# A change to a kernel

A Trainium2 kernel in raw Bass. Each change is traced through the code before it is run; then its result is given, and at the end why.

## The inputs

From the reference program:

~~~python
D_MODEL = 1024
BATCH = 1
SEQ = 1024
DEPTH = 1
DEC_BATCH = 8
DEC_SEQ = 4
PAST_LEN = 4096
PAGE_SIZE = 128
MIX = D_MODEL
DA_HEADS = 4
DA_QK = 64
DA_V = 2 * DA_QK
DA_W = DA_HEADS * DA_V
HG_HEADS = 4
HG_K = 128
HG_V = 128
HG_W = HG_HEADS * HG_V
HG_CHUNK = 16
N_BUCKETS = 32
MAX_DISTANCE = 128
Q_BLOCK = 128
N_GROUPS = 4
EXPERTS_PER_GROUP = 4
N_EXPERTS = N_GROUPS * EXPERTS_PER_GROUP
D_EXPERT = 256
EPS = 1e-6
SPLITS = (DA_HEADS * 2 * DA_QK, DA_HEADS * 2 * DA_QK, DA_W,
          HG_HEADS * HG_K, HG_HEADS * HG_K, HG_W, HG_W)
IN_TOTAL = sum(SPLITS)
kernel_name = 'hybrid_diffattn_hgrn2_hmoe_step'
~~~

The reference program's inputs, by name, type and shape:

~~~text
x_prompt: float32 [1, 1024, 1024]
x_sample: float32 [8, 4, 1024]
cache_k: float32 [1, 320, 128, 4, 128]
cache_v: float32 [1, 320, 128, 4, 128]
state_hgrn: float32 [1, 8, 4, 128, 128]
page_table: int32 [8, 32]
norm1_w: float32 [1, 1024]
w_in: float32 [1, 1024, 3584]
rel_bias: float32 [32, 4]
lambda_q1: float32 [1, 64]
lambda_k1: float32 [1, 64]
lambda_q2: float32 [1, 64]
lambda_k2: float32 [1, 64]
da_subln_w: float32 [1, 128]
hg_lb_logits: float32 [2, 512]
hg_norm_w: float32 [1, 128]
w_out: float32 [1, 1024, 1024]
norm2_w: float32 [1, 1024]
router_g_w: float32 [1, 1024, 4]
router_g_b: float32 [1, 4]
router_e_w: float32 [1, 1024, 16]
router_e_b: float32 [1, 16]
expert_w1: float32 [1, 16, 1024, 256]
expert_w3: float32 [1, 16, 1024, 256]
expert_w2: float32 [1, 16, 256, 1024]
final_norm_w: float32 [1024]
~~~

## The kernel

This version passes the check below. Parts that the changes do not touch are left out, as marked.

~~~python
import math
from contextlib import ExitStack
import numpy as np
import concourse.bass as bass
from concourse import mybir
F32 = mybir.dt.float32
I32 = mybir.dt.int32
U32 = mybir.dt.uint32
ALU = mybir.AluOpType
ACT = mybir.ActivationFunctionType
AX = mybir.AxisListType.X
ds = bass.ds
P = 128
D = 1024
KC = D // P
SEQ = 1024
NB, NT = 8, 4
SMP = NB * NT
TOK = SEQ + SMP
TILES = SEQ // P + 1
ROWS = [P] * (SEQ // P) + [SMP]
H = 4
QK = 64
HW = H * P
PAGES = 32
COLS = H * 2 * NT
NE, NG, EG, FF = 16, 4, 4, 256
CAP = 32
# ... lines 29 to 31 left out
NLEV = len(LEVELS)
BUCKETS = 32
EPS = 1e-6
NEG = -1e30
LAM_INIT = 0.8 - 0.6 * math.exp(-0.3 * 0)
CP = {}
def constants():
# ... lines 39 to 76 left out
    small = sum(x.shape[1] for x in parts)
# ... lines 78 to 80 left out
class Chain:
    def __init__(self, eng, sem):
        self.eng, self.sem, self.n, self.base = eng, sem, 0, 0
    def step(self, ins):
        ins.then_inc(self.sem, 1)
        self.n += 1
    def wait(self):
        self.eng.wait_ge(self.sem, self.base + self.n)
# ... lines 89 to 94 left out
def build(nc, x_prompt, x_sample, cache_k, cache_v, state_hgrn, page_table,
# ... lines 96 to 103 left out
    ye_d = nc.dram_tensor("expert_scratch", (CAP * P, D), F32, kind="Internal").ap()
# ... lines 105 to 122 left out
    with ExitStack() as ctx:
# ... lines 124 to 127 left out
        def sem(name):
            if name not in sems:
                sems[name] = nc.alloc_semaphore(name=name + part[0])
            return sems[name]
        arena = sb("arena", 8448 + 13056 + 21888 + 6144)
        at = [0]
        def take(cols, start=None):
            if start is None:
                start = at[0]
                at[0] += cols
            return arena[:, start:start + cols]
        A0 = 0
        hT = take(KC * TOK)
        B0 = at[0]
# ... lines 142 to 146 left out
        W0 = at[0]
        wring = [take(2048) for _ in range(2)]
        at[0] += 2048
        mixT = take(KC * TOK, A0)
        x_all = take(TILES * D, C0)
        knat = [take(HW, W0 + 4096), take(HW, W0 + 4096 + HW)]
        N0 = B0 + 2 * H * TOK
        X = [take(TOK, N0), take(TOK, N0 + TOK)]
        S = take(9 * P, N0 + 2 * TOK)
# ... lines 156 to 158 left out
        AT = take(1024, W0 + 4096)
        KdN = take(1024, W0 + 5120)
        KdM = take(NB * P, W0 + 5120)
        S0 = take(NB * P, W0 + 4096)
# ... lines 163 to 165 left out
        oN = take(H * SEQ, W0)
        osq_p = take(SEQ, W0 + H * SEQ)
# ... lines 168 to 170 left out
        R0 = C0 + 11264
        RING = 16
        ring = take(RING * HW, R0)
        kt = [take(8 * HW, C0), take(8 * HW, C0 + 8 * HW)]
        z = take(PAGES * 32 + SMP, W0)
        PT = take(9 * P, W0 + 1056)
        o_all = take(NB * P, W0 + 3232)
        qx, kn, qcur = (take(HW, R0 + RING * HW + HW * i) for i in range(3))
        o_sel = take(P, W0 + 4768)
        o16 = take(NB * P, W0 + 4896)
        osq = take(NB * P, W0)
        vnew = v_nat[0:SMP, 8 * HW:9 * HW]
        wout = take(KC * D, B0)
# ... lines 184 to 190 stand in the diff
        he = [take(FF, B0 + 4 * D), take(FF, B0 + 4 * D + 256)]
# ... lines 192 to 200 stand in the diff
            return tab[0:rows, a:a + n]
        ident = cst("ident")
        ones = sb("ones", P)[:, :]
        small = sb("small", 768)
        sat = [0]
        def sm(n, dt=F32):
            a = small[:, sat[0]:sat[0] + n]
            sat[0] += n
            return a if dt == F32 else a.bitcast(dt)
        n1w, n2w, lbT, omlb = sm(KC), sm(KC), sm(H), sm(H)
        lg0, lg1 = sm(H), sm(H)
        daw, hgw = sm(1), sm(1)
        ss, rstd = sm(TILES), sm(TILES)
        ss2, rstd2 = sm(TILES * H), sm(TILES * H)
        lamv, lamp, nlam = sm(4), sm(2), sm(1)
# ... lines 216 to 222 stand in the diff
        oms = sm(NB)
        ptab = sb("ptab", NB * PAGES, I32, 1)
        rbias = sm(20)
        wr = sb("wr", KC * 20)
# ... lines 227 to 232 left out
        lgall, gpad = rt(TILES * 20), rt(TILES * 8)
        g8, gi, e8, ei = rt(8), rt(8, U32), rt(8), rt(8, U32)
        gidx, v12, i12 = rt(TILES), rt(TILES * 2), rt(TILES * 2)
        gate1, gate2, ptop = rt(TILES), rt(TILES), rt(TILES)
        gexp = rt(TILES * 4)
        slotf, slot_i, row_i, row_j = rt(2 * TILES), rt(2 * TILES, I32), rt(2 * TILES, I32), rt(2 * TILES, I32)
# ... lines 239 to 242 left out
        ids_sb = take(CAP * 16, R0 + 6144).bitcast(I32)
        payload = take(TILES * 16, R0 + 6656).bitcast(I32)
        lm = take(TILES * 16, R0 + 6800)
        oh1, oh2, Mx, cum, rk = (take(TILES * 16, W0 + 4 * D + 144 * i) for i in range(5))
        cmp = take(CAP * 16, W0 + 4 * D + 720)
# ... lines 248 to 250 left out
        for kind, dst, c0 in (("T", hqT, HQ0), ("T", gT, HF0), ("N", hi, HI0), ("G", gate, GA0),
                              ("T", qT, Q0), ("T", kT, K0), ("N", v_nat, V0)):
            for half in range(2):
                slots.append((kind, dst, c0 + half * 256, half))
        items = []
        for s, (kind, dst, c0, half) in enumerate(slots):
            if kind == "T":
                items += [(s, kind, dst, half, c, n) for c in range(2) for n in range(3)]
            else:
                items += [(s, kind, dst, half, i, 0) for i in range(TILES)]
# ... lines 261 to 273 left out
        def head3(a, n, **kw):
            return a.rearrange("p (a b) -> p a b", b=n)
# ... lines 276 to 289 left out
        def _(sp):
# ... lines 291 to 293 left out
            sp.dma_start(x_all[0:SMP, 8 * D:9 * D], xs_v).then_inc(sem("x_in4"), 16)
            sp.dma_start(oh, table[:, SMALL:]).then_inc(sem("oh_in"), 16)
            def weights(s):
# ... lines 297 to 299 left out
                sp.dma_start(head3(wring[s % 2], 256), win_v[:, :, c0:c0 + 256]).then_inc(sem(f"w_in{s % 2}"), 16)
# ... lines 301 to 306 left out
            for h in range(H):
                base_h = h * P * 384
                rows_h = slice(32 * h, 32 * h + 32)
                for q4 in range(4):
                    for m in range(2):
                        r4 = slice(32 * h + 8 * q4 + 4 * m, 32 * h + 8 * q4 + 4 * m + 4)
                        sp.dma_start(blast[r4, :], bass.AP(tensor=band_d.tensor, offset=base_h + 127 + 32 * q4, ap=[[383, NT], [1, SMP]])).then_inc(sem("dbias"), 16)
                        sp.dma_start(bias4[r4, :], bass.AP(tensor=band_d.tensor, offset=base_h + 255 + 40 * q4, ap=[[383, NT], [1, NT]])).then_inc(sem("dbias"), 16)
                with nc.allow_non_contiguous_dma("one value a partition"):
                    sp.dma_start(farc[rows_h, :], bass.AP(tensor=band_d.tensor, offset=base_h, ap=[[384, 32], [1, 1]])).then_inc(sem("dbias"), 16)
            for s in range(4, 10):
                weights(s)
            for h in range(H):
                sp.wait_ge(sem("s0_free"), h + 1)
                sp.dma_start(head3(S0, P), st_v[h]).then_inc(sem("s0_in"), 16)
# ... lines 322 to 324 left out
                sp.dma_start(so_v[h], head3(S0, P)).then_inc(sem("snew_out"), 16)
# ... lines 326 to 333 left out
            for i in range(TILES):
                sp.wait_ge(sem("knat_ready"), i + 1)
                dst = ks_v if i == TILES - 1 else kp_v[:, i, :]
                sp.dma_start(dst, knat[i % 2][0:ROWS[i], :]).then_inc(sem(f"knat_out{i % 2}"), 16)
            sp.wait_ge(sem("ev_N"), upto["N"][-1])
            sp.dma_start(vp_v, head3(v_nat, HW)[:, 0:8, :]).then_inc(sem("out"), 16)
# ... lines 340 to 363 left out
            def values(b, last_one=False):
# ... lines 365 to 373 left out
                def put(j, src):
                    g, q4 = j // 4 % 4, j % 4
                    dst = ring[32 * q4:32 * q4 + 32, g * 4 * HW:(g + 1) * 4 * HW].rearrange("p (i d) -> p i d", i=4)
                    sp.dma_start(dst, src.rearrange("(i b) d -> b i d", b=32)).then_inc(sem(f"page{j % RING}"), 16)
# ... lines 378 to 383 left out
            sp.wait_ge(sem("prompt_done"), 1)
            sp.dma_start(head3(wout, D), wout_v).then_inc(sem("wout_in"), 16)
            sp.wait_ge(sem("wout_in"), 16)
            sp.wait_ge(sem("out"), 32)
# ... lines 388 to 394 stand in the diff
            nc.gpsimd.memset(head3(reset[:, 0:SEQ], P)[:, :, 0:1], 0.0).then_inc(sem("pool"), 1)
            nc.gpsimd.memset(head3(reset[:, SEQ:TOK], NT)[:, :, 0:1], 0.0).then_inc(sem("pool"), 1)
            phase_end(pool, 1)
            nc.gpsimd.memset(qcur, 0.0).then_inc(sem("qx"), 1)
            for j in range(4):
                for i in range(4):
                    pool.wait_ge(sem("qx"), 5 * j + i + 1)
                    nc.gpsimd.tensor_copy(qx[32 * i:32 * i + 32, :].rearrange("p (b h j t) -> p h j b t", b=NB, h=H, j=4)[:, :, j, :, :],
                                          head3(qT[32 * j:32 * j + 32, :], TOK)[:, :, SEQ:TOK].rearrange("p h (b t) -> p h b t", t=NT)).then_inc(sem("qx"), 1)
                pool.wait_ge(sem("qx"), 5 * j + 5)
                nc.gpsimd.tensor_copy(kn[0:32, :].rearrange("p (h j w) -> p h j w", h=H, j=4)[:, :, j, :],
                                      head3(kT[32 * j:32 * j + 32, :], TOK)[:, :, SEQ:TOK]).then_inc(sem("qx"), 1)
        @block.scalar
        def _(act):
            ch = Chain(act, sem("act"))
            act.dma_start(tab[:, :], table[:, 0:SMALL]).then_inc(sem("tab"), 16)
            act.wait_ge(sem("small0"), 1)
# ... lines 412 to 422 left out
            for dst, src in loads:
                with nc.allow_non_contiguous_dma("one column a partition"):
                    act.dma_start(dst, src).then_inc(sem("vecs"), 16)
            assert 16 * len(loads) == NV_TOTAL
            act.dma_start(ptab[:, :], page_table.rearrange("(a b) n -> a (b n)", a=1)).then_inc(sem("ptab_in"), 16)
            act.dma_start(rbias[:, 0:NG], router_g_b.broadcast_to([P, NG])).then_inc(sem("rw"), 16)
            act.dma_start(rbias[:, NG:20], router_e_b.broadcast_to([P, NE])).then_inc(sem("rw"), 16)
            wr3 = wr[:, :].rearrange("p (k n) -> p k n", n=20)
            act.dma_start(wr3[:, :, 0:NG], router_g_w.rearrange("l (k p) n -> p (l k) n", p=P)).then_inc(sem("rw"), 16)
            act.dma_start(wr3[:, :, NG:20], router_e_w.rearrange("l (k p) n -> p (l k) n", p=P)).then_inc(sem("rw"), 16)
# ... lines 433 to 444 stand in the diff
                if kind == "T":
                    col = (half * 2 + c) * TOK + n * N3
                    fn = ACT.Silu if dst is hqT else ACT.Sigmoid if dst is gT else ACT.Copy
                    nc.scalar.activation(dst[:, col:col + N3], bank(g)[:, 0:N3], fn,
                                         scale=QK ** -0.5 if dst is qT else 1.0).then_inc(sem("ev_T"), 1)
                else:
                    r = ROWS[c]
                    nc.scalar.activation(dst[0:r, c * HW + half * 256:c * HW + half * 256 + 256], bank(g)[0:r, 0:256],
                                         ACT.Silu).then_inc(sem("ev_G"), 1)
            act.wait_ge(sem("lam_ps"), 1)
            nc.scalar.activation(lamp, ps[4][:, 0:2], ACT.Exp).then_inc(sem("lam_e"), 1)
# ... lines 456 to 460 left out
            for h in range(H):
                act.wait_ge(sem("f_ready"), h + 1)
                sl = slice(h * TOK, (h + 1) * TOK)
                nc.scalar.activation(gT[:, sl], gT[:, sl], ACT.Ln).then_inc(sem("lnf"), 1)
# ... lines 465 to 468 left out
            for h in range(H):
                g = G_MIX + PER_HEAD * h
                for l in range(NLEV):
# ... lines 472 to 475 left out
                    nc.scalar.activation(x[:, 0:n], x[:, 0:n], ACT.Exp).then_inc(sem("expd"), 1)
# ... lines 477 to 480 left out
                nc.scalar.activation(X[0], gT[:, sl], ACT.Exp).then_inc(sem("etail"), 1)
                nc.scalar.activation(X[1], X[1], ACT.Exp).then_inc(sem("etail"), 1)
# ... lines 483 to 493 left out
            nc.scalar.activation(kkT[:, 0:4096], hi[:, 0:4096], ACT.Square).then_inc(sem("sq"), 1)
            nc.scalar.activation(gT[0:SMP, 1024:1536], hi[0:SMP, 4096:4608], ACT.Square).then_inc(sem("sq"), 1)
            act.wait_ge(sem("ms2"), 1)
            nc.scalar.activation(rstd2, ss2, ACT.Sqrt).then_inc(sem("rstd2"), 1)
            phase_end(act, 1)
            units = [(h, i) for h in range(H) for i in range(8)]
            def exps(n):
                h, i = units[n]
                for m in range(2):
# ... lines 503 to 505 left out
                    nc.scalar.activation(zp[n % 2][:, sl], zp[n % 2][:, sl], ACT.Exp, bias=a[:, m:m + 1],
                                         accum_out=a[:, 2 + m:3 + m]).then_inc(sem("p_ready"), 1)
            def squares(h):
                act.wait_ge(sem("o_kept"), 8 * (h + 1))
                nc.scalar.activation(osq_p, oN[:, h * SEQ:(h + 1) * SEQ], ACT.Square).then_inc(sem("o_sq"), 1)
            def rms(h):
                act.wait_ge(sem("o_ms"), h + 1)
                nc.scalar.activation(rstd2[:, 0:8], ss2[:, 0:8], ACT.Sqrt).then_inc(sem("o_rms"), 1)
# ... lines 514 to 531 left out
            def soft(b):
# ... lines 533 to 535 left out
                act.wait_ge(sem("nmx"), b + 1)
                nc.scalar.activation(z, z, ACT.Exp, bias=nmx, accum_out=sumc).then_inc(sem("z_exp"), 1)
# ... lines 538 to 551 left out
            nc.scalar.activation(osq[0:16, :], o16[0:16, :], ACT.Square).then_inc(sem("dsq"), 1)
            act.wait_ge(sem("dms"), 1)
            ch.step(nc.scalar.activation(oms[0:16, :], oms[0:16, :], ACT.Ln))
            ch.wait()
            nc.scalar.activation(oms[0:16, :], oms[0:16, :], ACT.Exp, scale=-0.5).then_inc(sem("drstd"), 1)
            act.wait_ge(sem("rw"), 64)
        @block.tensor
        def _(pe):
# ... lines 560 to 569 left out
                last_mm.then_inc(sem("xT_ps"), 1)
# ... lines 571 to 580 left out
            def project(g):
                s, kind, dst, half, c, n = items[g]
# ... lines 583 to 604 left out
            for h in range(H):
                if h:
                    pe.wait_ge(sem("o_ev"), 9 * h)
                for l in range(NLEV + 1):
# ... lines 609 to 615 left out
                    for c in range(8):
                        if l < NLEV:
                            a = b_ = X[l % 2][:, c * P:(c + 1) * P]
                        else:
                            a = tok(kkT, h, c)
                            b_ = tok(hqT, h, c)
                        mm = nc.tensor.matmul(ps[bb + c // 4][:, (c % 4) * P:(c % 4 + 1) * P], a, b_, start=True, stop=True)
                    if l >= NLEV - 2:
                        a = X[l % 2][:, SEQ:TOK] if l < NLEV else tok(kkT, h, 8)
                        b_ = X[l % 2][:, SEQ:TOK] if l < NLEV else tok(hqT, h, 8)
# ... lines 626 to 779 left out
            def top(b):
                pe.wait_ge(sem("mxc"), b + 1)
                nc.tensor.transpose(ps[6][0:1, 0:P], mxc, ident).then_inc(sem("mx_ps"), 1)
# ... lines 783 to 794 left out
            nc.tensor.matmul(ps[0][0:COLS, 0:NB], cst("rowsum"), sum_all, start=True, stop=True).then_inc(sem("dsum_ps"), 1)
# ... lines 796 to 804 left out
        def _(dve):
            V = nc.vector
            ch = Chain(dve, sem("dve"))
            def step(ins):
                ch.step(ins)
# ... lines 810 to 822 stand in the diff
            for i in range(TILES):
                r = ROWS[i]
                if i + 1 < TILES:
                    norm_tile(i + 1)
                dve.wait_ge(sem("xT_ps"), i + 1)
                for g in range(2):
                    o = head3(hT, TOK)[:, 4 * g:4 * g + 4, i * P:i * P + r]
                    last = V.tensor_tensor(o, head3(ps[(2 * i + g) % 8][:, :], P)[:, :, 0:r],
                                           n1w[:, 4 * g:4 * g + 4].unsqueeze(2).broadcast_to([P, 4, r]), ALU.mult)
# ... lines 832 to 834 left out
            for h in range(H):
                V.tensor_copy(rbw[0:BUCKETS + 1, h * P:(h + 1) * P], rb[0:BUCKETS + 1, h:h + 1].broadcast_to([BUCKETS + 1, P])).then_inc(sem("rbb"), 1)
# ... lines 837 to 840 left out
            step(V.tensor_tensor(nlam, lamp[:, 1:2], lamp[:, 0:1], ALU.subtract))
            step(V.tensor_scalar(nlam, nlam, -LAM_INIT, None, ALU.add))
            step(V.tensor_scalar(daw, daw, 1.0 - LAM_INIT, None, ALU.mult))
            step(V.scalar_tensor_tensor(out=comb[0:COLS, :], in0=cst("map2", COLS), scalar=nlam[0:COLS, :], in1=cst("map1", COLS), op0=ALU.mult, op1=ALU.add))
            V.tensor_tensor(lg1, lg0, lg1, ALU.subtract).then_inc(sem("lbd"), 1)
            dve.wait_ge(sem("lbe"), 1)
            step(V.tensor_scalar(omlb, lbT, -1.0, 1.0, ALU.mult, ALU.add))
            for h in range(H):
# ... lines 849 to 851 left out
                step(V.tensor_scalar(g, g, omlb[:, h:h + 1], lbT[:, h:h + 1], ALU.mult, ALU.add))
                V.tensor_scalar(kk, g, -1.0, 1.0, ALU.mult, ALU.add).then_inc(sem("f_ready"), 1)
                V.tensor_scalar(q, q, P ** -0.5, None, ALU.mult).then_inc(sem("q_ready"), 1)
            dve.wait_ge(sem("pool"), 3)
            for h in range(H):
                g = gT[:, h * TOK:(h + 1) * TOK]
                dve.wait_ge(sem("lnf"), h + 1)
                ch.step(V.tensor_tensor_scan(g, reset, g, 0.0, ALU.mult, ALU.add))
            def evacuate(g):
                s, kind, dst, half, c, n = items[g]
                dve.wait_ge(sem("proj"), g + 1)
                r = ROWS[c]
                V.tensor_copy(dst[0:r, c * HW + half * 256:c * HW + half * 256 + 256], bank(g)[0:r, 0:256]).then_inc(sem("ev_N"), 1)
# ... lines 865 to 875 left out
            ch.wait()
            k = 0
            lev = cst("level").bitcast(I32)
            for h in range(H):
# ... lines 880 to 889 left out
                def diff(l):
# ... lines 891 to 898 left out
                    V.tensor_tensor(xx[:, :, w:2 * w], gg[:, :, w:2 * w], mid, ALU.subtract).then_inc(sem("diff"), 1)
                def scale(l):
# ... lines 901 to 932 left out
                V.tensor_tensor(x1s, gs[:, :, NT - 1:NT].broadcast_to([P, NB, NT]), gs, ALU.subtract).then_inc(sem("tails"), 1)
# ... lines 934 to 939 left out
                ch.wait()
                dve.sem_inc(sem("state"), 1)
                for c in range(8):
                    dve.wait_ge(sem("ds_ps"), 8 * h + c + 1)
                    V.scalar_tensor_tensor(out=S[:, (c + 1) * P:(c + 2) * P], in0=S[:, c * P:(c + 1) * P],
                                           scalar=X[0][:, c * P + P - 1:c * P + P], in1=ps[6 + c % 2][:, 0:P],
                                           op0=ALU.mult, op1=ALU.add).then_inc(sem("state"), 1)
# ... lines 947 to 953 left out
                ch.wait()
# ... lines 955 to 961 left out
                ch.wait()
# ... lines 963 to 967 left out
            mean_eps(ss2, P).then_inc(sem("ms2"), 1)
# ... lines 969 to 981 left out
            for i in range(TILES):
# ... lines 983 to 985 left out
                V.tensor_copy(knat[i % 2][0:ROWS[i], :], ps[4 + i % 2][0:ROWS[i], :]).then_inc(sem("knat_ready"), 1)
            for i in range(TILES):
                dve.wait_ge(sem("og_ps"), i + 1)
                r = ROWS[i]
                V.tensor_scalar(head3(mixT, TOK)[:, 4:8, i * P:i * P + r], head3(ps[i % 2][:, :], P)[:, :, 0:r], hgw, None, ALU.mult).then_inc(sem("og_ev"), 1)
# ... lines 991 to 1005 left out
            def combine(n):
                h, i = units[n]
                w = (i + 1) * P
                a = att[:, 8 * (n % 2):8 * (n % 2) + 8]
                zb = zp[n % 2]
                dve.wait_ge(sem("p_ready"), 2 * n + 2)
                step(V.reciprocal(a[:, 4:6], a[:, 2:4]))
                step(V.tensor_tensor(a[:, 5:6], a[:, 5:6], nlam, ALU.mult))
                step(V.tensor_scalar(zb[:, 0:w], zb[:, 0:w], a[:, 4:5], None, ALU.mult))
                V.scalar_tensor_tensor(out=zb[:, 0:w], in0=zb[:, 1024:1024 + w], scalar=a[:, 5:6], in1=zb[:, 0:w],
                                       op0=ALU.mult, op1=ALU.add).then_inc(sem("a_ready"), 1)
            def mean_square(h):
                dve.wait_ge(sem("o_sq"), h + 1)
                step(V.tensor_reduce(ss2[:, 0:8], head3(osq_p, P), AX, ALU.add))
                mean_eps(ss2[:, 0:8], P).then_inc(sem("o_ms"), 1)
            def normalise(h):
# ... lines 1022 to 1024 left out
                V.tensor_tensor(o, o, rstd2[:, 0:8].unsqueeze(2).broadcast_to([P, 8, P]), ALU.mult).then_inc(sem("o_norm"), 1)
# ... lines 1026 to 1069 left out
            def take_scores(b):
# ... lines 1071 to 1076 left out
                ch.wait()
# ... lines 1078 to 1080 left out
                V.tensor_reduce(mxc, z, AX, ALU.max).then_inc(sem("mxc"), 1)
                dve.wait_ge(sem("mx_ps"), b + 1)
                ch.step(V.tensor_reduce(m32[0:1, :].rearrange("p (h c) -> p h c", h=H), ps[6][0:1, 0:P].rearrange("p (h i c) -> p h c i", h=H, i=4), AX, ALU.max))
                ch.wait()
                V.tensor_copy(mall[0:1, :].rearrange("p (h i c) -> p h i c", h=H, i=4),
                              m32[0:1, :].rearrange("p (h c) -> p h c", h=H).unsqueeze(2).broadcast_to([1, H, 4, 8])).then_inc(sem("mall"), 1)
                dve.wait_ge(sem("mb_ps"), b + 1)
                V.tensor_scalar(nmx, ps[7][:, 0:1], -1.0, None, ALU.mult).then_inc(sem("nmx"), 1)
            def keep_sums(b):
# ... lines 1090 to 1093 left out
                ch.wait()
                dve.sem_inc(sem("z_free"), 1)
            def keep_output(b):
                dve.wait_ge(sem("pv"), b + 1)
                ch.step(V.tensor_scalar(o_sel[0:COLS, :], ps[5][0:COLS, 0:P], cst("head", COLS)[:, 0:1], None, ALU.mult))
                for h in range(1, H):
                    ch.wait()
# ... lines 1101 to 1104 left out
                ch.wait()
# ... lines 1106 to 1136 left out
            ch.wait()
# ... lines 1138 to 1140 left out
            mean_eps(oms[0:16, :], P).then_inc(sem("dms"), 1)
            dve.wait_ge(sem("drstd"), 1)
            step(V.tensor_tensor(head3(o16[0:16, :], P), head3(o16[0:16, :], P), oms[0:16, :].unsqueeze(2).broadcast_to([16, NB, P]), ALU.mult))
            dve.sem_inc(sem("d_ready"), 1)
            dve.wait_ge(sem("dT_ps"), 1)
            for h in range(H):
                ch.step(V.tensor_scalar(head3(mixT[:, h * TOK + SEQ:(h + 1) * TOK], NT),
                                        ps[3][:, 0:128].rearrange("p (b h t) -> p b h t", b=NB, h=H)[:, :, h, :], daw, None, ALU.mult))
            ch.wait()
# ... lines 1150 to 1157 left out
        def _(sp):
            for g in range(4):
                sp.dma_start(head3(x1, D)[:, 2 * g:2 * g + 2, :],
                             xp_v[:, 2 * g:2 * g + 2, :]).then_inc(sem(f"x1_in{g}"), 16)
            sp.dma_start(x1[0:SMP, 8 * D:9 * D], xs_v).then_inc(sem("x1_in4"), 16)
            for i in range(TILES):
                sp.wait_ge(sem("xh_ready"), i + 1)
                sp.dma_start(rows_d[i * P:i * P + ROWS[i], :], xh[i % 2][0:ROWS[i], :]).then_inc(sem(f"xh_out{i % 2}"), 16)
# ... lines 1166 to 1176 left out
                    e = sp.value_load(eid[0:1, ds(t * 2 + s, 1)], min_val=0, max_val=NE - 1)
                    sp.wait_ge(sem("ye_ps"), t * 2 + s + 1)
                    sp.dma_start(wslot[s][:, 4096:6144].rearrange("p (k f) -> p k f", k=2),
                                 w2_v[ds(e * FF, FF), :].rearrange("(k p) f -> p k f", p=P)).then_inc(sem(f"wdown{s}"), 16)
            phase_end(sp, 2)
# ... lines 1182 to 1190 stand in the diff
            pool.wait_ge(sem("zeros"), 1)
            for j in range(SURE, CAP):
                pool.dma_start(ye_d[j * P:(j + 1) * P, :], zero_rows).then_inc(sem("zeros_out"), 16)
            nc.gpsimd.memset(ids_sb, 0).then_inc(sem("ids0"), 1)
            pool.wait_ge(sem("ids0"), 1)
            pool.dma_start(ids_d.rearrange("(p j) c -> p (j c)", p=P), ids_sb).then_inc(sem("ids0_out"), 16)
            nc.gpsimd.iota(payload.rearrange("p (i c) -> p i c", c=16), [[P, TILES], [0, 16]], base=0, channel_multiplier=1).then_inc(sem("payload"), 1)
# ... lines 1198 to 1200 left out
            for c in range(2):
                for i in range(TILES):
                    pool.indirect_dma_start(
                        out=ids_d, out_offset=bass.IndirectOffsetOnAxis(ap=row_i[0:ROWS[i], c * TILES + i:c * TILES + i + 1], axis=0),
                        in_=payload[0:ROWS[i], i * 16:(i + 1) * 16], in_offset=None).then_inc(sem("ids_out"), 16)
# ... lines 1206 to 1213 left out
            with pool.Fori(0, nit) as t:
                for s in range(2):
                    pool.wait_ge(sem("xgT_ps"), t * 2 + s + 1)
                    nc.gpsimd.tensor_copy(idx_cur[:, s:s + 1], ids_sb[:, ds((t * 2 + s) * 16, 1)]).then_inc(sem("idx"), 1)
                    pool.wait_ge(sem("idx"), t * 2 + s + 1)
                    pool.sem_inc(sem("idx_seen"), 1)
                    pool.indirect_dma_start(out=xg[s], out_offset=None, in_=rows_d,
# ... lines 1221 to 1246 stand in the diff
            nc.scalar.activation(gate2, gate2, ACT.Exp).then_inc(sem("eexp"), 1)
            phase_end(act, 1)
            turns = act.value_load(more_i[0:1, 0:1], min_val=1, max_val=PAIRS - 1)
            def silu(t, s):
# ... lines 1251 to 1256 left out
            def results(t, s):
# ... lines 1258 to 1262 left out
                rows = ye_d[ds((t * 2 + s) * P, P), :] if not isinstance(t, int) else ye_d[(t * 2 + s) * P:(t * 2 + s + 1) * P, :]
# ... lines 1264 to 1278 left out
            act.wait_ge(sem("ye_out1"), nit * 16 + 16)
            act.sem_inc(sem("ye_seen"), 1)
            phase_end(act, 2)
            act.dma_start(fw, final_norm_w.rearrange("(a n) -> a n", a=1).broadcast_to([P, D])).then_inc(sem("fw"), 16)
# ... lines 1283 to 1294 stand in the diff
                r = ROWS[i]
                if i >= 2:
                    pe.wait_ge(sem("x1_ready"), i - 1)
                for n in range(2):
# ... lines 1299 to 1302 left out
            def router(i):
                r = ROWS[i]
# ... lines 1305 to 1312 left out
                if i:
                    pe.wait_ge(sem("lg"), i)
# ... lines 1315 to 1323 left out
            nc.tensor.matmul(ps[7][:, 0:TILES * 16], cst("tri"), Mx, start=True, stop=False)
# ... lines 1325 to 1378 left out
        def _(dve):
            V = nc.vector
            ch = Chain(dve, sem("dve"))
            def step(ins):
                ch.step(ins)
                ch.wait()
            def mean_eps(a, n):
                return V.tensor_scalar(a, a, 1.0 / n, EPS, ALU.mult, ALU.add)
            def residual(i):
                r = ROWS[i]
                dve.wait_ge(sem(f"x1_in{i // 2}"), 16)
                dve.wait_ge(sem("x1_ps"), 2 * i + 2)
                for n in range(2):
                    xx = x1[0:r, i * D + n * 512:i * D + (n + 1) * 512]
                    last = V.tensor_tensor(xx, ps[2 * (i % 2) + n][0:r, :], xx, ALU.add)
# ... lines 1394 to 1402 stand in the diff
            def logits(i):
                r = ROWS[i]
                for g in range(2):
                    dve.wait_ge(sem("h2T_ps"), 2 * i + g + 1)
                    V.tensor_tensor(h2T[i % 2][:, 512 * g:512 * g + 512].rearrange("p (a b) -> p a b", b=P)[:, :, 0:r],
                                    head3(ps[4 + g][:, :], P)[:, :, 0:r],
# ... lines 1409 to 1444 stand in the diff
            o1, o2, M3, c3, r3 = (head3(a, NE) for a in (oh1, oh2, Mx, cum, rk))
            step(V.tensor_tensor(o1, iot, i3[:, :, 0:1].broadcast_to([P, TILES, NE]), ALU.is_equal))
            step(V.tensor_tensor(o2, iot, i3[:, :, 1:2].broadcast_to([P, TILES, NE]), ALU.is_equal))
            step(V.tensor_tensor(Mx, oh1, oh2, ALU.add))
            step(V.tensor_scalar(M3[:, 8, :], M3[:, 8, :], cst("valid"), None, ALU.mult))
            step(V.memset(c3[:, 0, :], 0.0))
            for i in range(1, TILES):
                step(V.tensor_tensor(c3[:, i, :], c3[:, i - 1, :], M3[:, i - 1, :], ALU.add))
            step(V.tensor_tensor(rk[:, 0:16], c3[:, 8, :], M3[:, 8, :], ALU.add))
            dve.sem_inc(sem("counts_in"), 1)
            dve.wait_ge(sem("gexp"), 1)
            step(V.tensor_reduce(ptop, head3(gexp, 4), AX, ALU.add))
            step(V.reciprocal(ptop, ptop))
            dve.wait_ge(sem("eexp"), 1)
            step(V.tensor_scalar(gate1, gate2, 1.0, None, ALU.add))
            step(V.reciprocal(gate1, gate1))
            step(V.tensor_tensor(gate1, gate1, ptop, ALU.mult))
            step(V.tensor_tensor(gate2, gate2, gate1, ALU.mult))
            dve.wait_ge(sem("rank_ps"), 1)
            step(V.tensor_scalar(cnt_i, ps[6][:, 64:80], 127.0, None, ALU.add))
            step(V.tensor_scalar(cnt_i, cnt_i, 7, None, ALU.logical_shift_right))
            step(V.tensor_copy(ntl, cnt_i))
            step(V.tensor_tensor_scan(endt, ones[:, 0:NE], ntl, 0.0, ALU.mult, ALU.add))
            step(V.tensor_tensor(base, endt, ntl, ALU.subtract))
            step(V.tensor_scalar(base, base, float(P), None, ALU.mult))
            step(V.tensor_tensor(r3, head3(ps[7][:, 0:TILES * 16], NE), base.unsqueeze(1).broadcast_to([P, TILES, NE]), ALU.add))
            for c, o in ((0, oh1), (1, oh2)):
                step(V.tensor_tensor(o, o, rk, ALU.mult))
                step(V.tensor_reduce(slotf[:, c * TILES:(c + 1) * TILES], head3(o, NE), AX, ALU.add))
            step(V.tensor_copy(slot_i, slotf))
            step(V.tensor_scalar(row_i, slot_i, P - 1, 5, ALU.bitwise_and, ALU.logical_shift_left))
            step(V.tensor_scalar(row_j, slot_i, 7, None, ALU.logical_shift_right))
# ... lines 1477 to 1479 left out
            step(V.tensor_tensor(c3_, endt.unsqueeze(1).broadcast_to([P, CAP, NE]), cst("iota").unsqueeze(2).broadcast_to([P, CAP, NE]), ALU.is_le))
            step(V.tensor_reduce(eid_f, c3_, AX, ALU.add))
# ... lines 1482 to 1484 left out
            step(V.tensor_scalar(more_i, nit_i, -1, None, ALU.add))
# ... lines 1486 to 1493 left out
            def rows(t, s):
                dve.wait_ge(sem("xgT_ps"), t * 2 + s + 3)
                dve.wait_ge(sem("h_ps"), t * 2 + s + 1)
                for g in range(2):
                    V.tensor_tensor(head3(xT[s][:, g * 512:(g + 1) * 512], P), head3(ps[g][:, :], P),
                                    n2w[:, 4 * g:4 * g + 4].unsqueeze(2).broadcast_to([P, 4, P]), ALU.mult).then_inc(sem("xT_s"), 1)
# ... lines 1500 to 1517 left out
            pair(0, True)
            with dve.Fori(0, turns) as t:
                pair(t + 1)
            results(turns, 1)
# ... lines 1522 to 1541 stand in the diff
        'final_norm_w']
_OUTS = [((1, SEQ, D), 'float32'), ((NB, NT, D), 'float32'), ((1, 1, SEQ, H, P), 'float32'), ((1, 1, SEQ, H, P), 'float32'),
         ((1, 1, H, P, P), 'float32'), ((1, NB, NT, H, P), 'float32'), ((1, NB, NT, H, P), 'float32'), ((1, NB, H, P, P), 'float32')]
def kernel(**inputs):
    import numpy as _np
# ... lines 1547 to 1563 left out
~~~

## The check

Each version is built for the chip and then run in the instruction-level simulator with its race detector on. The run must end, and the outputs must be finite and agree with the reference within bounds. A version can fail by a data race, a semaphore race, a deadlock, NaN or inf, wrong values, a read of memory that it has not written, or a refusal by the build. The simulator fills memory that was never written with NaN and refuses most reads of bytes that still belong to an earlier tile. The race detector takes semaphore waits and drains, with what follows from them, as order. Queue order serves between TensorE's matmuls and transposes, except in the row-tile case below; on another engine it does not order a compute instruction's write after an earlier compute instruction's read, whatever the distance. It also counts as data races, when nothing orders them, two engines on one PSUM bank and 32-partition quadrant, reads included; two matmuls from different row tiles of one tiling mode into one bank and quadrant; and two Pool instructions in which different Q7 cores both read or both write the same 16 partitions, the cores being counted from each operand's start partition. A wait on an engine's compute instruction covers its earlier compute instructions. Most reads of SBUF or PSUM bytes last written under another tensor's name are refused, padding included.

## Change 1, to the kernel above

~~~diff
--- before.py
+++ after.py
@@ -184,7 +184,7 @@
         x1 = take(TILES * D, C0)
         xh = [take(D, W0), take(D, W0 + D)]
         h2T = [take(D, W0 + 2 * D), take(D, W0 + 3 * D)]
-        sqj = take(D, W0 + 4 * D)
+        sqj = take(D, R0 + 7 * D)
         wslot = [take(6144, A0), take(6144, R0)]
         xg = [take(D, B0), take(D, B0 + D)]
         xT = [take(D, B0 + 2 * D), take(D, B0 + 3 * D)]
@@ -192,9 +192,9 @@
         heT = [take(FF, B0 + 5 * D), take(FF, B0 + 5 * D + 256)]
         ysb = [take(D, B0 + 6 * D), take(D, B0 + 7 * D)]
         zero_rows = take(D, R0)
-        ya = [take(D, B0), take(D, B0 + D)]
-        yb = [take(D, B0 + 2 * D), take(D, B0 + 3 * D)]
-        fw = take(D, B0 + 4 * D)
+        ya = [take(D, B0 + i * D) for i in range(3)]
+        yb = [take(D, B0 + (3 + i) * D) for i in range(3)]
+        fw = take(D, B0 + 6 * D)
         tab = sb("tab", SMALL)
         def cst(name, rows=P):
             a, n = CP[name]
@@ -216,7 +216,7 @@
         rb = sm(H)
         farc, blast, bias4, biasn = sm(1), sm(SMP), sm(NT), sm(NB * SMP)
         att = sm(16)
-        mxc, nmx, mcol = sm(1), sm(1), sm(1)
+        mxc, nmx, epsc = sm(1), sm(1), sm(1)
         mall, m32 = sm(P), sm(COLS)
         sumc, sum_all, rsum = sm(1), sm(NB), sm(NB)
         comb = sm(H * NT)
@@ -388,7 +388,9 @@
         @block.gpsimd
         def _(pool):
             nc.gpsimd.memset(ones[:, :], 1.0).then_inc(sem("ones"), 1)
-            nc.gpsimd.memset(small[:, :], 1.0).then_inc(sem("small0"), 1)
+            nc.gpsimd.memset(small[:, :], 1.0).then_inc(sem("small_ones"), 1)
+            pool.wait_ge(sem("small_ones"), 1)
+            nc.gpsimd.memset(epsc, EPS).then_inc(sem("small0"), 1)
             nc.gpsimd.memset(route[:, :], 0.0).then_inc(sem("route0"), 1)
             nc.gpsimd.memset(reset, 1.0).then_inc(sem("pool"), 1)
             pool.wait_ge(sem("pool"), 1)
@@ -433,12 +435,10 @@
             for i in range(TILES):
                 act.wait_ge(sem(f"x_in{i // 2}"), 16)
                 r = ROWS[i]
-                nc.scalar.activation(take(D, A0 + i * D)[0:r, :], x_all[0:r, i * D:(i + 1) * D], ACT.Square,
-                                     accum_out=ss[0:r, i:i + 1]).then_inc(sem("ss"), 1)
-            act.wait_ge(sem("ms"), 1)
-            ch.step(nc.scalar.activation(rstd, ss, ACT.Ln))
-            ch.wait()
-            nc.scalar.activation(rstd, rstd, ACT.Exp, scale=-0.5).then_inc(sem("rstd"), 1)
+                ch.step(nc.scalar.activation(take(D, A0 + i * D)[0:r, :], x_all[0:r, i * D:(i + 1) * D], ACT.Square,
+                                             accum_out=ss[0:r, i:i + 1]))
+                ch.wait()
+                nc.scalar.activation(rstd[0:r, i:i + 1], ss[0:r, i:i + 1], ACT.Sqrt, scale=1.0 / D, bias=epsc[0:r, :]).then_inc(sem("rms"), 1)
             def evacuate(g):
                 s, kind, dst, half, c, n = items[g]
                 act.wait_ge(sem("proj"), g + 1)
@@ -810,13 +810,11 @@
                 ch.wait()
             def mean_eps(a, n):
                 return V.tensor_scalar(a, a, 1.0 / n, EPS, ALU.mult, ALU.add)
-            dve.wait_ge(sem("ss"), TILES)
-            dve.wait_ge(sem("small0"), 1)
-            mean_eps(ss, D).then_inc(sem("ms"), 1)
-            dve.wait_ge(sem("rstd"), 1)
             def norm_tile(i):
                 r = ROWS[i]
                 xi = x_all[0:r, i * D:(i + 1) * D]
+                dve.wait_ge(sem("rms"), i + 1)
+                step(V.reciprocal(rstd[0:r, i:i + 1], rstd[0:r, i:i + 1]))
                 V.tensor_scalar(xi, xi, rstd[0:r, i:i + 1], None, ALU.mult).then_inc(sem("xn"), 1)
             norm_tile(0)
             dve.wait_ge(sem("vecs"), NV_TOTAL)
@@ -1182,9 +1180,9 @@
             for i in range(TILES):
                 sp.wait_ge(sem("y_ready"), i + 1)
                 dst = ys_v if i == TILES - 1 else yp_v[:, i, :]
-                sp.dma_start(dst, ya[i % 2][0:ROWS[i], :]).then_inc(sem(f"y_out{i % 2}"), 16)
-            sp.wait_ge(sem("y_out0"), 16 * 5)
-            sp.wait_ge(sem("y_out1"), 16 * 4)
+                sp.dma_start(dst, ya[i % 3][0:ROWS[i], :]).then_inc(sem(f"y_out{i % 3}"), 16)
+            for i in range(3):
+                sp.wait_ge(sem(f"y_out{i}"), 16 * 3)
         @block.gpsimd
         def _(pool):
             nc.gpsimd.memset(zero_rows, 0.0).then_inc(sem("zeros"), 1)
@@ -1221,26 +1219,22 @@
                                             in_offset=bass.IndirectOffsetOnAxis(ap=idx_cur[:, s:s + 1], axis=0)).then_inc(sem(f"xg_in{s}"), 16)
             phase_end(pool, 2)
             for i in range(TILES):
-                if i >= 2:
-                    pool.wait_ge(sem("yb_free"), i - 1)
-                    pool.wait_ge(sem(f"y_out{i % 2}"), 16 * (i // 2))
+                if i >= 3:
+                    pool.wait_ge(sem("ssf"), i - 2)
+                    pool.wait_ge(sem(f"y_out{i % 3}"), 16 * (i // 3))
                 for c, buf in enumerate((ya, yb)):
-                    pool.indirect_dma_start(out=buf[i % 2][0:ROWS[i], :], out_offset=None, in_=ye_d,
-                                            in_offset=bass.IndirectOffsetOnAxis(ap=slot_i[0:ROWS[i], c * TILES + i:c * TILES + i + 1], axis=0)).then_inc(sem(f"yg{c}{i % 2}"), 16)
+                    pool.indirect_dma_start(out=buf[i % 3][0:ROWS[i], :], out_offset=None, in_=ye_d,
+                                            in_offset=bass.IndirectOffsetOnAxis(ap=slot_i[0:ROWS[i], c * TILES + i:c * TILES + i + 1], axis=0)).then_inc(sem(f"yg{c}{i % 3}"), 16)
         @block.scalar
         def _(act):
             ch = Chain(act, sem("act"))
             for i in range(TILES):
                 r = ROWS[i]
                 act.wait_ge(sem("x1_ready"), i + 1)
-                if i:
-                    act.wait_ge(sem("ss1"), i)
                 nc.scalar.activation(sqj[0:r, :], x1[0:r, i * D:(i + 1) * D], ACT.Square,
                                      accum_out=ss[0:r, i:i + 1]).then_inc(sem("ss1"), 1)
-                act.wait_ge(sem("ms1"), i + 1)
-                ch.step(nc.scalar.activation(rstd[0:r, i:i + 1], ss[0:r, i:i + 1], ACT.Ln))
-                ch.wait()
-                nc.scalar.activation(rstd[0:r, i:i + 1], rstd[0:r, i:i + 1], ACT.Exp, scale=-0.5).then_inc(sem("rstd1"), 1)
+                act.wait_ge(sem("ss1"), i + 1)
+                nc.scalar.activation(rstd[0:r, i:i + 1], ss[0:r, i:i + 1], ACT.Sqrt, scale=1.0 / D, bias=epsc[0:r, :]).then_inc(sem("rms1"), 1)
             act.wait_ge(sem("gshift"), 1)
             nc.scalar.activation(gexp, gexp, ACT.Exp).then_inc(sem("gexp"), 1)
             act.wait_ge(sem("eshift"), 1)
@@ -1283,12 +1277,10 @@
             for i in range(TILES):
                 r = ROWS[i]
                 act.wait_ge(sem("x2_ready"), i + 1)
-                nc.scalar.activation(yb[i % 2][0:r, :], ya[i % 2][0:r, :], ACT.Square,
+                nc.scalar.activation(yb[i % 3][0:r, :], ya[i % 3][0:r, :], ACT.Square,
                                      accum_out=ss[0:r, i:i + 1]).then_inc(sem("ssf"), 1)
-                act.wait_ge(sem("msf"), i + 1)
-                ch.step(nc.scalar.activation(rstd[0:r, i:i + 1], ss[0:r, i:i + 1], ACT.Ln))
-                ch.wait()
-                nc.scalar.activation(rstd[0:r, i:i + 1], rstd[0:r, i:i + 1], ACT.Exp, scale=-0.5).then_inc(sem("rstdf"), 1)
+                act.wait_ge(sem("ssf"), i + 1)
+                nc.scalar.activation(rstd[0:r, i:i + 1], ss[0:r, i:i + 1], ACT.Sqrt, scale=1.0 / D, bias=epsc[0:r, :]).then_inc(sem("rmsf"), 1)
         @block.tensor
         def _(pe):
             def project(i):
@@ -1394,9 +1386,8 @@
                 last.then_inc(sem("x1_ready"), 1)
             def norm2(i):
                 r = ROWS[i]
-                dve.wait_ge(sem("ss1"), i + 1)
-                mean_eps(ss[0:r, i:i + 1], D).then_inc(sem("ms1"), 1)
-                dve.wait_ge(sem("rstd1"), i + 1)
+                dve.wait_ge(sem("rms1"), i + 1)
+                step(V.reciprocal(rstd[0:r, i:i + 1], rstd[0:r, i:i + 1]))
                 if i >= 2:
                     dve.wait_ge(sem(f"xh_out{i % 2}"), 16 * (i // 2))
                 V.tensor_scalar(xh[i % 2][0:r, :], x1[0:r, i * D:(i + 1) * D], rstd[0:r, i:i + 1], None, ALU.mult).then_inc(sem("xh_ready"), 1)
@@ -1409,36 +1400,34 @@
                                     n2w[:, 4 * g:4 * g + 4].unsqueeze(2).broadcast_to([P, 4, r]), ALU.mult).then_inc(sem("h2T"), 1)
                 dve.wait_ge(sem("lg_ps"), i + 1)
                 V.tensor_tensor(lgall[0:r, i * 20:(i + 1) * 20], ps[6][0:r, 0:20], rbias[0:r, :], ALU.add).then_inc(sem("lg"), 1)
+            lg3 = head3(lgall, 20)
+            ohg, off = head3(oh1[:, 0:36], NG), head3(oh2[:, 0:36], NG)
+            step(V.memset(gpad, -3e38))
+            def choose(i):
+                dve.wait_ge(sem("lg"), i + 1)
+                step(V.tensor_copy(head3(gpad, 8)[:, i, 0:NG], lg3[:, i, 0:NG]))
+                step(V.max(g8, gpad[:, i * 8:(i + 1) * 8]))
+                ch.step(V.tensor_scalar(gexp[:, i * 4:(i + 1) * 4], lgall[:, i * 20:i * 20 + 4], g8[:, 0:1], None, ALU.subtract))
+                step(V.max_index(gi, g8, gpad[:, i * 8:(i + 1) * 8]))
+                step(V.tensor_copy(gidx[:, i:i + 1], gi[:, 0:1]))
+                step(V.tensor_tensor(ohg[:, i, :], cst("iota")[:, 0:NG], gidx[:, i:i + 1].broadcast_to([P, NG]), ALU.is_equal))
+                ch.step(V.tensor_scalar(off[:, i, :], ohg[:, i, :], -NEG, NEG, ALU.mult, ALU.add))
+                lmi = lm[:, i * 16:(i + 1) * 16].rearrange("p (g e) -> p g e", e=EG)
+                lei = lgall[:, i * 20 + NG:(i + 1) * 20].rearrange("p (g e) -> p g e", e=EG)
+                step(V.tensor_tensor(lmi, lei, ohg[:, i, :].unsqueeze(2).broadcast_to([P, NG, EG]), ALU.mult))
+                step(V.tensor_tensor(lmi, lmi, off[:, i, :].unsqueeze(2).broadcast_to([P, NG, EG]), ALU.add))
+                step(V.max(e8, lm[:, i * 16:(i + 1) * 16]))
+                ch.step(V.tensor_copy(v12[:, 2 * i:2 * i + 2], e8[:, 0:2]))
+                step(V.max_index(ei, e8, lm[:, i * 16:(i + 1) * 16]))
+                step(V.tensor_copy(i12[:, 2 * i:2 * i + 2], ei[:, 0:2]))
             residual(0)
             for i in range(TILES):
                 norm2(i)
                 if i + 1 < TILES:
                     residual(i + 1)
                 logits(i)
-            dve.wait_ge(sem("lg"), TILES)
-            lg3 = head3(lgall, 20)
-            step(V.memset(gpad, -3e38))
-            step(V.tensor_copy(head3(gpad, 8)[:, :, 0:NG], lg3[:, :, 0:NG]))
-            for i in range(TILES):
-                step(V.max(g8, gpad[:, i * 8:(i + 1) * 8]))
-                step(V.max_index(gi, g8, gpad[:, i * 8:(i + 1) * 8]))
-                step(V.tensor_copy(gidx[:, i:i + 1], gi[:, 0:1]))
-                step(V.tensor_scalar(gexp[:, i * 4:(i + 1) * 4], lgall[:, i * 20:i * 20 + 4], g8[:, 0:1], None, ALU.subtract))
+                choose(i)
             dve.sem_inc(sem("gshift"), 1)
-            ohg = head3(oh1[:, 0:36], NG)
-            step(V.tensor_tensor(ohg, cst("iota")[:, 0:NG].unsqueeze(1).broadcast_to([P, TILES, NG]),
-                                 gidx.unsqueeze(2).broadcast_to([P, TILES, NG]), ALU.is_equal))
-            off = head3(oh2[:, 0:36], NG)
-            step(V.tensor_scalar(off, ohg, -NEG, NEG, ALU.mult, ALU.add))
-            for i in range(TILES):
-                lmi = lm[:, i * 16:(i + 1) * 16].rearrange("p (g e) -> p g e", e=EG)
-                lei = lgall[:, i * 20 + NG:(i + 1) * 20].rearrange("p (g e) -> p g e", e=EG)
-                step(V.tensor_tensor(lmi, lei, ohg[:, i, :].unsqueeze(2).broadcast_to([P, NG, EG]), ALU.mult))
-                step(V.tensor_tensor(lmi, lmi, off[:, i, :].unsqueeze(2).broadcast_to([P, NG, EG]), ALU.add))
-                step(V.max(e8, lm[:, i * 16:(i + 1) * 16]))
-                step(V.max_index(ei, e8, lm[:, i * 16:(i + 1) * 16]))
-                step(V.tensor_copy(v12[:, 2 * i:2 * i + 2], e8[:, 0:2]))
-                step(V.tensor_copy(i12[:, 2 * i:2 * i + 2], ei[:, 0:2]))
             v3, i3 = head3(v12, 2), head3(i12, 2)
             V.tensor_tensor(gate2.unsqueeze(2), v3[:, :, 1:2], v3[:, :, 0:1], ALU.subtract).then_inc(sem("eshift"), 1)
             iot = cst("iota")[:, 0:NE].unsqueeze(1).broadcast_to([P, TILES, NE])
@@ -1522,20 +1511,24 @@
             phase_end(dve, 2)
             dve.wait_ge(sem("fw"), 16)
             ch2 = Chain(dve, sem("dve_last"))
-            for i in range(TILES):
+            def combine(i):
                 r = ROWS[i]
-                xi = x1[0:r, i * D:(i + 1) * D]
                 for c in range(2):
-                    dve.wait_ge(sem(f"yg{c}{i % 2}"), 16 * (i // 2 + 1))
-                a_, b_ = ya[i % 2][0:r, :], yb[i % 2][0:r, :]
-                ch2.step(V.scalar_tensor_tensor(out=a_, in0=a_, scalar=gate1[0:r, i:i + 1], in1=xi, op0=ALU.mult, op1=ALU.add))
+                    dve.wait_ge(sem(f"yg{c}{i % 3}"), 16 * (i // 3 + 1))
+                a_, b_ = ya[i % 3][0:r, :], yb[i % 3][0:r, :]
+                ch2.step(V.scalar_tensor_tensor(out=a_, in0=a_, scalar=gate1[0:r, i:i + 1], in1=x1[0:r, i * D:(i + 1) * D], op0=ALU.mult, op1=ALU.add))
                 ch2.wait()
                 V.scalar_tensor_tensor(out=a_, in0=b_, scalar=gate2[0:r, i:i + 1], in1=a_, op0=ALU.mult, op1=ALU.add).then_inc(sem("x2_ready"), 1)
-                dve.wait_ge(sem("ssf"), i + 1)
-                dve.sem_inc(sem("yb_free"), 1)
-                mean_eps(ss[0:r, i:i + 1], D).then_inc(sem("msf"), 1)
-                dve.wait_ge(sem("rstdf"), i + 1)
-                V.scalar_tensor_tensor(out=a_, in0=a_, scalar=rstd[0:r, i:i + 1], in1=fw[0:r, :], op0=ALU.mult, op1=ALU.mult).then_inc(sem("y_ready"), 1)
+            combine(0)
+            for i in range(TILES):
+                if i + 1 < TILES:
+                    combine(i + 1)
+                r = ROWS[i]
+                dve.wait_ge(sem("rmsf"), i + 1)
+                ch2.step(V.reciprocal(rstd[0:r, i:i + 1], rstd[0:r, i:i + 1]))
+                ch2.wait()
+                V.scalar_tensor_tensor(out=ya[i % 3][0:r, :], in0=ya[i % 3][0:r, :], scalar=rstd[0:r, i:i + 1], in1=fw[0:r, :],
+                                       op0=ALU.mult, op1=ALU.mult).then_inc(sem("y_ready"), 1)
 _INS = ['x_prompt', 'x_sample', 'cache_k', 'cache_v', 'state_hgrn', 'page_table', 'norm1_w', 'w_in', 'rel_bias',
         'lambda_q1', 'lambda_k1', 'lambda_q2', 'lambda_k2', 'da_subln_w', 'hg_lb_logits', 'hg_norm_w', 'w_out',
         'norm2_w', 'router_g_w', 'router_g_b', 'router_e_w', 'router_e_b', 'expert_w1', 'expert_w3', 'expert_w2',
~~~

### Trace

1. The diff, hunk by hunk.
   - `sqj` moves from W0+4096 to R0+7168.
   - `ya`, `yb` become three buffers each, at B0..B0+3D and B0+3D..B0+6D; `fw` moves to B0+6D.
   - `mcol` becomes `epsc`, one column of `small`.
   - Pool: `small` is set to 1.0 (`small_ones`), a wait follows, then `epsc` is set to EPS (`small0`).
   - ACT, block one: each tile does Square into `take(D, A0 + i * D)`, then Sqrt into its `rstd` column, and increments `rms`. The semaphores `ss`, `ms`, `rstd` go.
   - DVE, block one: the waits on `ss` TILES, `small0` and `rstd` go; `norm_tile(i)` waits `rms` i+1 and takes a reciprocal.
   - SP, Pool, tail: indices go mod 3; `yb_free` gives way to `ssf`.
   - ACT, block two: Ln/Exp gives way to Sqrt (`rms1`, `rmsf`).
   - DVE, block two: `norm2` takes the reciprocal; routing choice moves into `choose(i)` per tile; the final loop runs `combine(i + 1)` ahead.

2. `sqj`. R0 is C0+11264. `wslot[1]` fills R0..R0+6144, `ids_sb` up to 6656, `payload` up to 6800, `lm` 6800..6944. `sqj` is 7168..8192, inside the old `ring` (16*512 = 8192). At W0+4096 it would have met `oh1`, which `choose` now writes while ACT still squares later tiles; the move removes that overlap. Two successive squares on `sqj` are ordered by `act.wait_ge(sem("ss1"), i + 1)`, which stands before the next trip.

3. `epsc`. Could ACT read 1.0 in place of EPS, or the two memsets race? Pool waits `small_ones` before the second memset, and `small0` now follows that memset. ACT executes `act.wait_ge(sem("small0"), 1)` before its loads and the Sqrt. DVE lost its own wait, but its first use of `small` follows `rms` >= 1, which ACT raised after `small0`. Closed. A per-partition bias operand with an immediate scale is legal for ACTIVATE.

4. ACT and DVE statistics, block one. For tile 0: Square writes `ss[:,0]`, `ch.wait()` covers it, Sqrt writes `rstd[:,0]`, `rms` = 1. DVE waits 1, takes the reciprocal in place, waits its chain, multiplies. For tile 8, 32 rows are used on both sides. The `rstd` columns are distinct, so this data flow is ordered. sqrt(ss/D + EPS) followed by a reciprocal gives the same value as before.

5. The removed wait had a second effect to check: where does Square put its main output? `take(D, A0 + i * D)` has an explicit start, so it is columns i*1024..i*1024+1023 of the arena from A0 = 0. And `hT = take(KC * TOK)` is the first allocation, at columns 0..8447. The discarded squares therefore land on `hT`. Formerly `dve.wait_ge(sem("ss"), TILES)` put all nine squares before any normalisation, hence before any write of `hT`.

6. Does something else now order them? DVE at trip i = 0:
   - `norm_tile(0)` waits `rms` >= 1, then `vecs`.
   - the loop calls `norm_tile(1)`, waiting `rms` >= 2.
   - it waits `xT_ps` >= 1, then writes `head3(hT, TOK)[:, 4 * g:4 * g + 4, 0:128]`: columns k*1056..k*1056+127 for k = 0..7, namely 0, 1056, 2112, 3168, 4224, 5280, 6336, 7392 onwards.

   So squares 0 and 1 (columns 0..2047) are known complete. Square 2 writes 2048..3071, and DVE writes 2112..2239 (k = 2). Square 3 covers 3072..4095, against 3168..3295. The same holds for k = 4..7.

7. Is ACT held back or DVE held forward? ACT at i = 2 waits only `x_in1` and its own chain; nothing there concerns `xT_ps` or the `hT` write. DVE's `vecs` counts DMAs that ACT issued before the squares, so it says nothing of square 2. `xT_ps` comes from PE; lines 560 to 569 are left out, but the printed producers feeding it for tile 0 (`xn`) need only the first square. The Trainium architecture page says engines run in parallel and synchronize only through semaphores. No printed edge exists in either direction between ACT's square 2 and DVE's first `hT` write.

8. A middle trip: at i = 4 DVE knows `rms` >= 6, squares 0..5 done. It writes k = 6 at 6336+512 = 6848..6975, within square 6 (6144..7167), which is unordered; k = 7 at 7392+512 = 7904..8031 falls in square 7 (7168..8191). At the last trip, i = 8, `norm_tile` is no longer called; `rms` >= 9 was met at i = 7, so only the earlier trips are exposed. A late square also overwrites normalised values in `hT` with x squared, so wrong values are possible behind the race.

9. Block two, `norm2`. `rms1` i+1 precedes the reciprocal, and its `step` precedes the multiply. The wait on `ss1` before Sqrt stands on ACT. `choose(i)` waits `lg` i+1; `g8` is read by the unwaited `gexp` subtract, but the following `step` of `max_index` waits both counts before the next `V.max(g8, ...)`. The `off` step is likewise covered by the next `step`. `gshift` rises after the last trip's final wait. Rows above 32 of tile 8 come from the `route` memset to zero. This closes.

10. Tail. At i = 3 Pool waits `ssf` >= 1 and `y_out0` >= 16: square 0 has finished with `yb[0]`, and tile 0's store with `ya[0]`. At i = 8 it waits `ssf` >= 6 and `y_out2` >= 32, tile 5's. Each `y_out` ends at 48, as SP expects. DVE's `yg` waits are 16*(i//3+1). `combine(i + 1)` needs gathers that depend on tiles i-2 and earlier, so no cycle arises. `fw` at B0+6D overlays `ysb[0]`; its DMA follows `phase_end(act, 2)`, while the wait on `ye_out0` stands in unprinted lines, so that point stays open.

11. Weighing. The pair in steps 5 to 8 exists on every schedule, because the missing edge is structural and does not depend on timing. It comes early, in the first input normalisation, before anything in block two. Wrong values could follow from it but rank behind an unordered write-write pair seen by the race detector. The forecast is a data race between ACT's discarded Square output and DVE's writes of `hT`.

Verdict before the run: it fails with a data race (chance of passing: 4 in 100).

### Result

The version failed with a data race.

~~~text
RaceCondition: Single-core race (core 0)
WRITE(arena) without proper synchronization with prior op WRITE(arena) which is Activation instruction #22, but this WRITE is only synchronized with Activation instructions through #21.
Prior Instruction I-1641 : ACT Activation wait:S[x_in1]>=16 out=[dt.float32@arena_set+2048:[[49536, 128], [1, 1024]], dt.float32@small_set+36:[[768, 128], [1, 1]]] in=[dt.float32@arena_set+23552:[[49536, 128], [1, 1024]], 0, 1, 0] func=ActivationFunctionType.Square  update:S[act]++1
Current Instruction I-5139 : DVE TensorTensor wait:S[xT_ps]>=1 out=[dt.float32@arena_set:[[49536, 128], [1056, 4], [1, 128]]] in=[dt.float32@bank0_set:[[512, 128], [1, 512]], dt.float32@small_set:[[768, 128], [1, 4], [0, 128]]] op=AluOpType.mult 
~~~

## Trying a fix

Steps 5 to 7 found this fault: Activation instruction #22 is tile 2's Square, writing arena columns 2048 to 3071, and I-5139 is DVE's first `hT` write, with only instruction #21 covered. A repair must put all squares, through `rms`, before that write.

~~~diff
--- before.py
+++ after.py
@@ -823,4 +823,6 @@
                 if i + 1 < TILES:
                     norm_tile(i + 1)
+                if i == 0:
+                    dve.wait_ge(sem("rms"), TILES)
                 dve.wait_ge(sem("xT_ps"), i + 1)
                 for g in range(2):
~~~

ACT raises `rms` only after `ch.wait()` covers each Square, so count 9 orders every discarded square before `hT` is first written. The squares wait only for input DMAs, Pool's `small0` and ACT's own chain, so no printed cycle can form, and the per-tile statistics stay. The remaining risk is a second fault in block two or the tail, around the new place of `sqj` or `fw`; their printed orders hold, so passing is likely. Chance of passing: 86 in 100.

The patched version passed the check.

The pass confirms that the wait orders the discarded squares before `hT` is written; the patched version was not run on a chip. It cures the fault with a little more order than needed. "A repair must put all squares" is false: trip 0 reaches only squares 0 to 7, square 8 is first met at trip 6, and a separate buffer would do. All `hT` writes now give up their overlap with the squares.

## Why change 1 failed

Before the change, `dve.wait_ge(sem("ss"), TILES)` put all nine squares ahead of any `hT` write, which protected the shared columns. The deciding rule, from the Trainium skill's architecture page, is that engines synchronize only through semaphores and unsynced access to the same memory is a real hazard. A chip could be harmed: a late Square would overwrite normalised values. How often that would happen was not measured.

The trace in hindsight. The forecast was right, and steps 5 to 7 decided it.

Step 5 overstates one thing, "The discarded squares therefore land on `hT`". Square 8 spans 8192..9215 and `hT` ends at 8447, so 768 columns of it fall past `hT`, from B0 on. The verdict is untouched.

Step 4 says too much with "gives the same value as before". The formula is the same, but Sqrt with a reciprocal and Ln with Exp are different approximations, so the results agree only within their error.

Step 7 leans on left-out PE lines for `xT_ps`; the message settles that. Step 10 left the `ye_out0` wait open; the patched version keeps that code, so the check found no fault there.

To carry over. When one wait for all tiles becomes a wait per tile, check what else the old wait ordered, in particular discarded outputs of accumulating activations that are parked in a buffer another engine fills next.
